# A change to a kernel

A Trainium2 kernel in Tile. Each change is traced through the code before it is run; then its result is given, and at the end why.

## The inputs

From the reference program:

~~~python
D_MODEL = 1024
BATCH = 1
SEQ = 512
DEPTH = 2
CHUNK = 64
N_A = DEPTH // 2
N_B = DEPTH - N_A
HGRN_EXPAND = 128
HGRN_HEADS = D_MODEL // 128
HGRN_FDIM = HGRN_HEADS * HGRN_EXPAND
HGRN_VDIM = D_MODEL // HGRN_HEADS
DIFF_HEADS = D_MODEL // 128
DIFF_HEAD_DIM = D_MODEL // DIFF_HEADS // 2
Q_BLOCK = 128
REL_BUCKETS = 32
REL_MAX_DIST = 128
D_FF = 4 * D_MODEL
EPS = 1e-6
NEG_INF = -1e30
DEPTH_2 = 1
MEM_LEN = 256
ATTN_HEADS = 16
ATTN_KV_HEADS = 4
HEAD_DIM = 64
WINDOW = 128
BLOCK = 128
SSD_EXPAND = 2
D_INNER = SSD_EXPAND * D_MODEL
SSD_HEAD_DIM = 64
SSD_HEADS = D_INNER // SSD_HEAD_DIM
SSD_GROUPS = 8
D_STATE = 128
CONV_K = 5
CHUNK_2 = 128
X_HEADS = 4
X_HEAD_DIM = 128
D_FF_2 = 4 * D_MODEL
Q_W = ATTN_HEADS * HEAD_DIM
KV_W = ATTN_KV_HEADS * HEAD_DIM
BC_W = SSD_GROUPS * D_STATE
XBC_W = D_INNER + 2 * BC_W
DT_W = 2 * SSD_HEADS
GATE_W = 2 * D_MODEL
OFF_K = Q_W
OFF_V = OFF_K + KV_W
OFF_Z = OFF_V + KV_W
OFF_XBC = OFF_Z + D_INNER
OFF_DT = OFF_XBC + XBC_W
def setup_inputs(seed=0):
    out = dict(first_inputs(seed))
    for name, value in second_inputs(seed + 1).items():
        if name != "x":
            out[name + "_2"] = value
    return out
def setup_inputs(seed=0):
    import zlib
    import numpy as np
    out = dict(_drawn_inputs(seed))
    spreads = {}
    factors = {'b_norm_pre': 3.893,
     'norm_mix_2': 7.063,
     'attn_sink_2': 8.0,
     'conv_b_2': 8.0,
     'd_skip_2': 8.0,
     'ssd_norm_2': 8.0,
     'norm_cross_2': 8.0,
     'norm_mem_2': 8.0,
     'norm_ffn_2': 4.789,
     'norm_final_2': 2.932}
    for name, (base, spread) in spreads.items():
        noise = np.random.default_rng([zlib.crc32(name.encode()), seed]).standard_normal(out[name].shape)
        drawn = base * np.exp(spread * noise) if base else spread * noise
        out[name] = __import__('jax').numpy.asarray(drawn.astype(out[name].dtype))
    for name, factor in factors.items():
        out[name] = (out[name] * factor).astype(out[name].dtype)
    return out
~~~

## The kernel

This version passes the check below. Parts that the changes do not touch are left out, as marked.

~~~python
import math
from contextlib import ExitStack
import numpy as np
import concourse.bass as bass
import concourse.tile as tile
from concourse import mybir
F32 = mybir.dt.float32
F32R = mybir.dt.float32r
U8 = mybir.dt.uint8
AF = mybir.ActivationFunctionType
ALU = mybir.AluOpType
AX = mybir.AxisListType
PSUM = bass.MemoryType.PSUM
DRAM = bass.MemoryType.DRAM
P = 128
S = 512
D = 1024
NT = 4
EPS = 1e-6
BIG = 1e30
def shape_constants():
    s = np.arange(P)[:, None]
# ... lines 23 to 26 left out
        same = (s // (2 * b)) == (t // (2 * b))
# ... lines 28 to 48 left out
def vw(ap, off, dims):
    return bass.AP(tensor=ap.tensor, offset=ap.offset + off, ap=[list(ap.ap[0])] + [list(x) for x in dims])
def dr(ap, off, dims):
    return bass.AP(tensor=ap.tensor, offset=ap.offset + off, ap=[list(x) for x in dims])
class Weights:
    def __init__(s, nc, raw_p, spl_p, specs, live, raws):
        s.nc, s.raw_p, s.spl_p, s.specs, s.live, s.raws = nc, raw_p, spl_p, specs, live, raws
        s.half = [(i, j) for i, sp in enumerate(specs) for j in range(s._parts(sp))]
        s.first = []
        n = 0
        for sp in specs:
            s.first.append(n)
            n += s._parts(sp)
        s.first.append(n)
        s.raw, s.hl = {}, {}
        s.n_dma = s.n_spl = s.n_get = 0
    @staticmethod
    def _parts(sp):
        return max(1, sp[1] // 4)
    def _dma(s, q):
# ... lines 69 to 71 left out
        raw = s.raw_p.tile([P, 1024], F32, tag="raw", name="raw")
# ... lines 73 to 82 left out
        s.raw[q] = v
    def _split(s, q):
        i, j = s.half[q]
        name, nk, cols = s.specs[i][:3]
        gain = s.specs[i][3] if len(s.specs[i]) > 3 else None
        w = sum(c[3] for c in cols)
        r = s.raw.pop(q)
        kp = min(4, nk)
        hl = s.spl_p.tile([P, 2, kp * w], F32R, tag="hl", name="hl")
        h = hl[:, 0].rearrange("p (k n) -> p k n", k=kp)
        l = hl[:, 1].rearrange("p (k n) -> p k n", k=kp)
        if gain is None:
            s.nc.scalar.activation(out=h, in_=r, func=AF.Copy)
            eng = s.nc.gpsimd if name in s.on_pool else s.nc.vector
            eng.tensor_tensor(out=l, in0=r, in1=h.bitcast(F32), op=ALU.subtract)
        else:
            for k in range(4):
                g = s.gain(gain, 4 * j + k)
                s.nc.scalar.activation(out=h[:, k], in_=r[:, k], func=AF.Copy, scale=g)
                s.nc.vector.scalar_tensor_tensor(out=l[:, k], in0=r[:, k], scalar=g, in1=h[:, k].bitcast(F32),
                                                 op0=ALU.mult, op1=ALU.subtract)
        s.hl.setdefault(i, []).append((h, l))
    def ahead(s, i):
        n = s.first[-1]
        while s.n_spl < n and s.n_spl < s.first[i] + s.live:
            s._loads()
            s._split(s.n_spl)
            s.n_spl += 1
        s._loads()
    def _loads(s):
        while s.n_dma < s.first[-1] and s.n_dma < s.n_spl + s.raws:
            s._dma(s.n_dma)
            s.n_dma += 1
    def get(s, name, hold=None):
        i = s.n_get
        assert s.specs[i][0] == name, (s.specs[i][0], name)
        s.n_get += 1
        s.ahead(i if hold is None else hold)
        assert len(s.hl[i]) == s._parts(s.specs[i]), name
        r = s.hl.pop(i)
        return [(h[:, k], l[:, k]) for h, l in r for k in range(h.shape[1])]
class Work:
    def __init__(s, t, words):
        s.t, s.words = t, words
        s.phase()
    def phase(s):
        s.pos, s.tags = 0, {}
    def top(s, words, i):
        return s.t[:, s.words - (i + 1) * words:s.words - i * words]
    def get(s, tag, words, bufs=1):
        if tag not in s.tags:
            s.tags[tag] = [s.pos, words, bufs, 0]
            s.pos += words * bufs
            assert s.pos <= s.words, (tag, s.pos, s.words)
        e = s.tags[tag]
        assert e[1] == words and e[2] == bufs
        o = e[0] + (e[3] % bufs) * words
        e[3] += 1
        return s.t[:, o:o + words]
def together(*works, until=None):
    works = list(works)
    while works:
        for w in list(works):
            try:
                mark = next(w)
            except StopIteration:
                mark = until
            if mark == until and (until or w.gi_frame is None):
                works.remove(w)
def body(ctx, tc, I, out, dbg=None, stop=None):
    nc = tc.nc
    dbg = dbg or {}
    pool = lambda name, bufs, **k: ctx.enter_context(tc.tile_pool(name=name, bufs=bufs, **k))
    const = pool("const", 1)
    fix = pool("fix", 1)
    raw_p = pool("raw", 3)
    spl_p = pool("spl", 6)
    sm = pool("sm", 6)
    ps_m = pool("ps_m", 3, space=PSUM)
    ps_s = pool("ps_s", 5, space=PSUM)
    drp = pool("drp", 1, space=DRAM)
    def PM():
        return ps_m.tile([P, 512], F32, tag="m", name="psm")
    def PS():
        return ps_s.tile([P, 512], F32, tag="s", name="pss")
    W = lambda n: I[n]
    awin, kvw, win = I["a_w_in"][0], I["w_kv"], I["w_in_2"][0]
    specs = []
    def ig(j):
        specs.append((f"i{j}", 8, [(awin, 0, 2048 + 256 * j, 256)]))
    def fq(h):
        specs.append((f"fq{h}", 8, [(awin, 0, 1024 + 128 * h, 128), (awin, 0, 128 * h, 128)]))
    def gg(j):
        specs.append((f"g{j}", 8, [(awin, 0, 3072 + 256 * j, 256)]))
    def full(name, ap, c0, n=256, gain=None):
        specs.append((name, 8, [(ap, 0, c0, n)], gain))
    def halfk(name, ap, k0, ncol=4):
        for u in range(ncol):
            specs.append((f"{name}{u}", 4, [(ap, k0, 256 * u, 256)]))
    def mlp_specs(pre, up, down):
        for q in range(4):
            for u in range(4):
                full(f"{pre}up{q}{u}", up, q * 1024 + u * 256)
            if q < 3:
                for u in range(4):
                    specs.append((f"{pre}dn{q}{u}", 8, [(down, q * 8, 256 * u, 256)]))
            else:
                halfk(f"{pre}dn3a", down, 24)
                halfk(f"{pre}dn3b", down, 28)
# ... lines 192 to 208 left out
    OFF_K, OFF_V, OFF_Z, OFF_X, OFF_DT, OFF_G = 1024, 1280, 1536, 3584, 7680, 7744
    wssd = I["w_ssd_branch_2"][0]
    def sxbc(g):
        full(f"sx{g}", win, OFF_X + 256 * g)
        specs.append((f"sbc{g}", 8, [(win, 0, OFF_X + 2048 + 128 * g, 128), (win, 0, OFF_X + 3072 + 128 * g, 128)]))
    def so3(g):
        for u in range(2):
            specs.append((f"so3{g}{u}", 2, [(wssd, 2 * g, 512 * u, 512)]))
    sxbc(0)
    full("dt", win, OFF_DT, 64)
    for g in range(8):
        full(f"sz{g}", win, OFF_Z + 256 * g)
        if g < 7:
            sxbc(g + 1)
        else:
            so3(6)
        if g in (2, 4, 6):
# ... lines 226 to 240 left out
    WT = Weights(nc, raw_p, spl_p, specs, 6, 3)
    WT.on_pool = {"m0up00", "m0up01", "m1up00", "m1up01", "sx0", "sbc0", "xq0", "xq1", "m2up00", "m2up01"}
    h = fix.tile([P, NT, D], F32, name="h")
    ACC = fix.tile([P, NT * D], F32, name="ACC")
    acc = ACC.rearrange("p (t d) -> p t d", t=NT)
    XTh = fix.tile([P, 8, S], F32R, name="XTh")
    XTl = fix.tile([P, 8, S], F32R, name="XTl")
    UAh = fix.tile([P, 4, S], F32R, name="UAh")
    UAl = fix.tile([P, 4, S], F32R, name="UAl")
    ident = const.tile([P, P], F32, name="ident")
# ... lines 251 to 255 left out
    eps = const.tile([P, 1], F32, name="eps")
    nc.vector.memset(eps, EPS)
    one = const.tile([P, 1], F32, name="one")
    nc.vector.memset(one, 1.0)
    masks = const.tile([P, 8, P], U8, name="masks")
    def colof(nm, k):
        c = col[nm] + k
        return COL[:, c:c + 1]
    st = {}
    def open_b():
        st["ctx"] = ExitStack()
        bp = st["ctx"].enter_context(tc.tile_pool(name="bp", bufs=1))
        ev = st["ctx"].enter_context(tc.tile_pool(name="ev", bufs=2))
        st["UBh"] = bp.tile([P, 4, S], F32R, name="UBh")
        st["UBl"] = bp.tile([P, 4, S], F32R, name="UBl")
        st["GP"] = bp.tile([P, D], F32, name="GP")
        st["ev"] = ev
        WW = 8448
        st["wk"] = Work(bp.tile([P, WW], F32, name="WK"), WW)
    open_b()
    ctx.callback(lambda: st["ctx"].close())
    g_first = st["GP"]
    nc.gpsimd.dma_start(g_first, dr(I["a_norm_pre"], 0, [[0, P], [1, D]]))
    def uk(k):
        if k < 4:
            return UAh[:, k], UAl[:, k]
        return st["UBh"][:, k - 4], st["UBl"][:, k - 4]
    def xk(k):
        return XTh[:, k], XTl[:, k]
    def mm3(ps, a, b, first, last):
        nc.tensor.matmul(ps, a[0], b[0], start=first, stop=False)
        nc.tensor.matmul(ps, a[0], b[1], start=False, stop=False)
        nc.tensor.matmul(ps, a[1], b[0], start=False, stop=last)
    def split(dst, src, scale=None):
        hi, lo = dst
        if scale is None:
            nc.scalar.activation(out=hi, in_=src, func=AF.Copy)
            nc.vector.tensor_tensor(out=lo, in0=src, in1=hi.bitcast(F32), op=ALU.subtract)
        else:
            nc.scalar.activation(out=hi, in_=src, func=AF.Copy, scale=scale)
            nc.vector.scalar_tensor_tensor(out=lo, in0=src, scalar=scale, in1=hi.bitcast(F32), op0=ALU.mult, op1=ALU.subtract)
    def rstd(ss, n, width):
        sd = sm.tile([P, 8], F32, tag="sd", name="sd")[:, :width]
        nc.scalar.activation(out=sd, in_=ss, func=AF.Sqrt, scale=1.0 / n, bias=eps)
        r = sm.tile([P, 8], F32, tag="rr", name="rr")[:, :width]
        nc.vector.reciprocal(out=r, in_=sd)
        return r
    def ev_y():
        return st["ev"].tile([P, D], F32, tag="y", name="y")
    def norm_places(first, n):
        top = st["wk"].top
        st["junk"] = top(1024, first)
        ys = [top(1024, first + 1 + i) for i in range(n)]
        st["i"] = 0
        def y():
            st["i"] += 1
            i = st["i"] % (n + 2)
            return ys[i] if i < n else ev_y()
        st["y"] = y
    def ssq(src):
        ss = sm.tile([P, 8], F32, tag="ss", name="ss")[:, :1]
        nc.scalar.activation(out=st["junk"], in_=src, func=AF.Square, accum_out=ss)
        return ss
    def gains(*aps):
        out = []
        for i, ap in enumerate(aps):
            g = st["wk"].top(1024, i)
            nc.gpsimd.dma_start(g, dr(ap, 0, [[0, P], [1, D]]))
            out.append(g)
        return out
    def norm_T(t, src, gain, dst):
        r = rstd(ssq(src), D, 1)
        y = st["y"]()
        if gain is None:
            nc.vector.tensor_scalar(out=y, in0=src, scalar1=r, scalar2=None, op0=ALU.mult)
        else:
            nc.vector.scalar_tensor_tensor(out=y, in0=src, scalar=r, in1=gain, op0=ALU.mult, op1=ALU.mult)
        for kb in range(2):
            ps = PS()
            for j in range(4):
                k = kb * 4 + j
                nc.tensor.transpose(ps[:, j * P:(j + 1) * P], y[:, k * P:(k + 1) * P], ident)
            dh, dl = dst(kb)
            tk = slice(t * P, (t + 1) * P)
            split((dh[:, :, tk], dl[:, :, tk]), ps.rearrange("p (k n) -> p k n", k=4))
    def XB(kb):
        return XTh[:, 4 * kb:4 * kb + 4], XTl[:, 4 * kb:4 * kb + 4]
    def feat(w, src, evac, n_k=8, width=S):
        for n in range(2):
            ps = PM()
            for k in range(n_k):
                wh, wl = w[k]
                c = slice(n * P, (n + 1) * P)
                mm3(ps[:, :width], (wh[:, c], wl[:, c]), src(k), k == 0, k == n_k - 1)
            evac(n, ps[:, :width])
    def feat_first(ws, src, evacs):
        pss = [[(PM if i == 0 else PS)() for n in range(2)] for i, _ in enumerate(ws)]
        for hf in range(2):
            for w, pp in zip(ws, pss):
                for n in range(2):
                    for k in range(8):
# ... lines 357 to 360 left out
                        mm3(pp[n][:, tk], (wh[:, c], wl[:, c]), (xh[:, tk], xl[:, tk]), k == 0, k == 7)
        for pp, ev in zip(pss, evacs):
            for n in range(2):
                ev(n, pp[n])
    def tok(w, src, evac, n_k=8, tiles=NT):
        for t in range(0, tiles, 2):
            ps = PM()
            for j in range(2):
                o = ps[:, j * 256:(j + 1) * 256]
                tk = slice((t + j) * P, (t + j + 1) * P)
                for k in range(n_k):
                    xh, xl = src(k)
                    mm3(o, (xh[:, tk], xl[:, tk]), w[k], k == 0, k == n_k - 1)
            evac(slice(t, t + 2), ps.rearrange("p (a b) -> p a b", a=2))
# ... lines 375 to 389 left out
    def add_to(dst, ps, first):
        if first:
            nc.vector.tensor_copy(out=dst, in_=ps)
        else:
            nc.vector.tensor_tensor(out=dst, in0=ps, in1=dst, op=ALU.add)
    def load_gp(ap):
        nc.scalar.dma_start(st["GP"], dr(ap, 0, [[0, P], [1, D]]))
    def post_norm(t):
        ss = ssq(acc[:, t])
        nc.gpsimd.tensor_tensor(out=acc[:, t], in0=acc[:, t], in1=st["GP"], op=ALU.mult)
        r = rstd(ss, D, 1)
        nc.vector.scalar_tensor_tensor(out=h[:, t], in0=acc[:, t], scalar=r, in1=h[:, t], op0=ALU.mult, op1=ALU.add)
    def dump(name, ap, t):
        if name in dbg:
            nc.sync.dma_start(dbg[name][t * P:(t + 1) * P, :], ap)
    def mlp(pre, post, after):
        wk = st["wk"]
        wk.phase()
        first = {}
        def up_evac(u):
            def f(n, ps):
                i = u * 2 + n
                rl = wk.get("rl", 512, 3)
                nc.scalar.activation(out=rl, in_=ps, func=AF.Relu)
                sq = wk.get("sq", 512, 3)
                nc.vector.tensor_tensor(out=sq, in0=rl, in1=ps, op=ALU.mult)
                split(uk(i), sq)
            return f
        for q in range(4):
            us = 0
            if q == 0:
                i0 = WT.n_get
                ws = [WT.get(f"{pre}up00"), WT.get(f"{pre}up01", hold=i0)]
                feat_first(ws, xk, [up_evac(0), up_evac(1)])
                us = 2
            for u in range(us, 4):
                feat(WT.get(f"{pre}up{q}{u}"), xk, up_evac(u))
            if q < 3:
                for u in range(4):
                    def ev(t, ps, u=u, q=q):
                        if post:
                            add_to(acc[:, t, u * 256:(u + 1) * 256], ps, q == 0)
                        else:
                            add_to(h[:, t, u * 256:(u + 1) * 256], ps, False)
                    tok(WT.get(f"{pre}dn{q}{u}"), uk, ev)
            else:
                dst = acc if post else h
                for u in range(4):
                    tok(WT.get(f"{pre}dn3a{u}"), uk,
                        lambda t, ps, u=u: add_to(dst[:, t, u * 256:(u + 1) * 256], ps, False), n_k=4)
                last_rows(f"{pre}dn3b", lambda k: uk(k + 4),
                          lambda t, up, ps: add_to(dst[:, t, up * 512:(up + 1) * 512], ps, False), after)
    norm_places(0, 2)
    for t in range(NT):
        norm_T(t, h[:, t], g_first, XB)
    load_gp(I["a_norm_post"][0])
    rows = [("a_lb", 0, 8), ("a_gate_norm", 0, 1), ("b_subln", 0, 1), ("ssd_norm_2", 0, 16), ("b_norm_pre", 0, 8),
            ("kv_norm", None, 8)]
    col = {}
    n_rows = sum(r[2] for r in rows)
    ROWS = st["ev"].tile([P, D], F32, tag="y", name="y")[:n_rows, :P]
    o = 0
    for nm, i, n in rows:
        src = I[nm] if i is None else I[nm][i]
        nc.scalar.dma_start(ROWS[o:o + n], src.rearrange("(k p) -> k p", p=P))
        col[nm] = o
        o += n
    COL = const.tile([P, n_rows], F32, name="COL")
    WT.gain = lambda nm, k: COL[:, col[nm] + k:col[nm] + k + 1]
    ps = PS()
    nc.tensor.transpose(ps[:, :n_rows], ROWS, ident[:n_rows, :n_rows])
    nc.scalar.activation(out=COL, in_=ps[:, :n_rows], func=AF.Copy)
    y = st["ev"].tile([P, D], F32, tag="y", name="y")
    nc.scalar.dma_start(y, I["c_masks"].rearrange("p a b -> p (a b)"))
    nc.vector.tensor_copy(out=masks, in_=y.rearrange("p (a b) -> p a b", a=8))
    wk = st["wk"]
    lbt = const.tile([P, 4, 8], F32, name="lbt")
    a0 = COL[:, col["a_lb"]:col["a_lb"] + 8]
    e_, p_, lb, oml = (lbt[:, i] for i in range(4))
    nc.vector.tensor_tensor(out=e_, in0=a0, in1=a0, op=ALU.subtract)
    nc.scalar.activation(out=e_, in_=e_, func=AF.Exp)
    nc.vector.reciprocal(out=p_, in_=e_)
    nc.vector.tensor_tensor(out=p_, in0=e_, in1=p_, op=ALU.mult)
    nc.vector.tensor_tensor(out=lb, in0=p_, in1=p_, op=ALU.subtract)
    nc.vector.tensor_scalar(out=oml, in0=lb, scalar1=-1.0, scalar2=1.0, op0=ALU.mult, op1=ALU.add)
    def tables():
        band = const.tile([P, 384], F32, name="band")
        nc.scalar.dma_start(band, I["c_band"])
        CW = const.tile([P, 192], F32, name="CW")
        ev = st["ev"]
        for i in range(2):
            y = ev.tile([P, D], F32, tag="y", name="y")
            n = 96
            if i == 0:
                nc.scalar.dma_start(y[:n, :P], I["conv_w_2"][0, 0:3].rearrange("j (k p) -> (j k) p", p=P))
            else:
                nc.scalar.dma_start(y[:64, :P], I["conv_w_2"][0, 3:5].rearrange("j (k p) -> (j k) p", p=P))
                nc.scalar.dma_start(y[64:96, :P], I["conv_b_2"][0].rearrange("(k p) -> k p", p=P))
            ps = PS()
            nc.tensor.transpose(ps[:, :n], y[:n, :P], ident[:n, :n])
            nc.scalar.activation(out=CW[:, i * 96:(i + 1) * 96], in_=ps[:, :n], func=AF.Copy)
        dtb = const.tile([64, 1], F32, name="dtb")
        nc.scalar.dma_start(dtb, dr(I["dt_bias_2"], 0, [[1, 64], [1, 1]]))
        Aneg = const.tile([64, 1], F32, name="Aneg")
        nc.scalar.dma_start(Aneg, dr(I["a_log_2"], 0, [[1, 64], [1, 1]]))
        nc.scalar.activation(out=Aneg, in_=Aneg, func=AF.Exp)
        nc.vector.tensor_scalar(out=Aneg, in0=Aneg, scalar1=-1.0, scalar2=None, op0=ALU.mult)
        Dsk = const.tile([P, 32], F32, name="Dsk")
        nc.scalar.dma_start(Dsk, dr(I["d_skip_2"], 0, [[0, P], [1, 32]]))
        sink = const.tile([P, 16], F32, name="sink")
        nc.scalar.dma_start(sink, dr(I["attn_sink_2"], 0, [[0, P], [1, 16]]))
        nsink = const.tile([P, 16], F32, name="nsink")
        nc.vector.tensor_scalar(out=nsink, in0=sink, scalar1=-1.0, scalar2=None, op0=ALU.mult)
        y = ev.tile([P, D], F32, tag="y", name="y")
        nc.scalar.dma_start(y[:, 0:256], dr(I["b_lambda"], 0, [[0, P], [1, 256]]))
        lam4 = const.tile([P, 4], F32, name="lam4")
        for i in range(2):
            nc.vector.scalar_tensor_tensor(out=y[:, 256:320], in0=y[:, i * 128:i * 128 + 64], scalar=1.0, in1=y[:, i * 128 + 64:i * 128 + 128],
                                           op0=ALU.mult, op1=ALU.mult, accum_out=lam4[:, i:i + 1])
        nc.scalar.activation(out=lam4[:, 0:2], in_=lam4[:, 0:2], func=AF.Exp)
        lam_init = 0.8 - 0.6 * math.exp(-0.3)
        mlam, subc = lam4[:, 2:3], lam4[:, 3:4]
        nc.vector.tensor_tensor(out=mlam, in0=lam4[:, 1:2], in1=lam4[:, 0:1], op=ALU.subtract)
        nc.vector.tensor_scalar(out=mlam, in0=mlam, scalar1=-lam_init, scalar2=None, op0=ALU.add)
        nc.vector.tensor_scalar(out=subc, in0=colof("b_subln", 0), scalar1=1.0 - lam_init, scalar2=None, op0=ALU.mult)
        y = ev.tile([P, D], F32, tag="y", name="y")
        nc.scalar.dma_start(y[:32, 0:640], I["c_onehot"])
        nc.scalar.dma_start(y[:32, 640:656], I["rel_bias"])
        biasD = drp.tile([16, 640], F32, name="biasD")
        y2 = ev.tile([P, D], F32, tag="y", name="y")
        for c0, c1 in ((0, 512), (512, 640)):
            ps = PS()
            nc.tensor.matmul(ps[:16, :c1 - c0], y[:32, 640:656], y[:32, c0:c1], start=True, stop=True)
            nc.scalar.activation(out=y2[:16, c0:c1], in_=ps[:16, :c1 - c0], func=AF.Copy)
        nc.scalar.dma_start(biasD, y2[:16, 0:640])
        biasR = drp.tile([16, P * 641], F32, name="biasR")
        for m in range(16):
            nc.gpsimd.dma_start(dr(biasR, m * P * 641, [[641, P], [1, 640]]), dr(biasD, m * 640, [[0, P], [1, 640]]))
        return band, CW, dtb, Aneg, Dsk, sink, nsink, mlam, subc, biasR
    def hgrn_v(j):
        b = (j % 2) * 2048
        return ACC[:, b:b + 1024].rearrange("p (t n) -> p t n", t=NT)
    def hgrn_g(j):
        b = (j % 2) * 2048 + 1024
        return ACC[:, b:b + 1024].rearrange("p (t n) -> p t n", t=NT)
    def hgrn_head(hd, Z, G):
        j, vo = hd // 2, (hd % 2) * P
        v, sg = hgrn_v(j)[:, :, vo:vo + P], hgrn_g(j)[:, :, vo:vo + P]
        F, H = Z[:, 0:512], Z[:, 512:1024]
        PT = wk.get("PT", 512, 2)
        PT4 = PT.rearrange("p (c l) -> p c l", c=4)
        def scores():
            ps = PS()
            for c in range(4):
                tk = slice(c * P, (c + 1) * P)
                nc.tensor.matmul(ps[:, tk], H[:, tk], F[:, tk], start=True, stop=True)
            return ps.rearrange("p (c l) -> p c l", c=4)
        ps = scores()
        yield
        nc.vector.tensor_tensor(out=PT4, in0=ps, in1=vw(ident, 0, [[0, 4], [1, P]]), op=ALU.mult)
        nc.vector.tensor_tensor(out=F, in0=F, in1=G, op=ALU.mult)
        G2 = wk.get("G2", 256, 2)
        cur, oth = G, G2
        PO = st["ev"].tile([P, D], F32, tag="y", name="PO")
        for li, b in enumerate((1, 2, 4, 8, 16, 32, 64, 128)):
            nb = S // (2 * b)
            if b < 128:
                ps = scores()
            else:
                psf = PS()
                for c in range(2):
                    nc.tensor.matmul(psf[:, c * P:(c + 1) * P], H[:, 2 * c * P:(2 * c + 1) * P],
                                     F[:, (2 * c + 1) * P:(2 * c + 2) * P], start=True, stop=True)
            yield
            z = vw(Z, b, [[512 - b, 2], [2 * b, nb], [1, b]])
            g = vw(cur, 0, [[1, 2], [2, nb], [0, b]])
            if b < 128:
                nc.vector.copy_predicated(PT4, vw(masks, li * P, [[0, 4], [1, P]]), ps)
                nc.vector.tensor_tensor(out=z, in0=z, in1=g, op=ALU.mult)
                gg = vw(cur, 0, [[2, nb], [1, 2]])
                nc.vector.tensor_tensor(out=oth[:, :nb], in0=gg[:, :, 0], in1=gg[:, :, 1], op=ALU.mult)
                cur, oth = oth, cur
            else:
                nc.vector.tensor_tensor(out=z, in0=z, in1=g, op=ALU.mult)
                nc.tensor.matmul(psf[:, 256:512], H[:, 0:P], F[:, 256:512], start=True, stop=True)
                ps2 = PS()
                nc.tensor.matmul(ps2[:, 0:256], H[:, P:2 * P], F[:, 256:512], start=True, stop=True)
                nc.scalar.activation(out=PO[:, 0:512], in_=psf, func=AF.Copy)
                nc.scalar.activation(out=PO[:, 512:768], in_=ps2[:, 0:256], func=AF.Copy)
        yield "levels"
        diag = lambda c: PT[:, c * P:(c + 1) * P]
        off = {(0, 1): 0, (2, 3): 128, (0, 2): 256, (0, 3): 384, (1, 2): 512, (1, 3): 640}
        po = PS()
        for t in range(NT):
            for s_ in range(t + 1):
                lh = diag(t) if s_ == t else PO[:, off[s_, t]:off[s_, t] + P]
                nc.tensor.matmul(po[:, t * P:(t + 1) * P], lh, v[:, s_], start=s_ == 0, stop=s_ == t)
        yield
        y = st["ev"].tile([P, D], F32, tag="y", name="y")
        ss = sm.tile([P, 8], F32, tag="ss", name="ss")[:, :4]
        nc.scalar.activation(out=y[:, :512], in_=po, func=AF.Square)
        nc.vector.tensor_reduce(out=ss, in_=y[:, :512].rearrange("p (t n) -> p t n", t=4), axis=AX.X, op=ALU.add)
        r = rstd(ss, P, 4)
        y2 = y[:, 512:1024]
        for t in range(NT):
            nc.vector.scalar_tensor_tensor(out=y2[:, t * P:(t + 1) * P], in0=po[:, t * P:(t + 1) * P], scalar=r[:, t:t + 1],
                                           in1=sg[:, t], op0=ALU.mult, op1=ALU.mult)
        yield
        pt = PS()
        for t in range(NT):
            nc.tensor.transpose(pt[:, t * P:(t + 1) * P], y2[:, t * P:(t + 1) * P], ident)
        split(uk(hd), pt, colof("a_gate_norm", 0))
        yield
    wk.phase()
    for j in range(4):
        v, sg = hgrn_v(j), hgrn_g(j)
        def g_evac(t, ps):
            nc.scalar.activation(out=sg[:, t], in_=ps, func=AF.Sigmoid)
            nc.vector.tensor_tensor(out=sg[:, t], in0=sg[:, t], in1=ps, op=ALU.mult)
        def values_gates():
            tok(WT.get(f"i{j}"), xk, lambda t, ps: nc.scalar.activation(out=v[:, t], in_=ps, func=AF.Copy))
            tok(WT.get(f"g{j}"), xk, g_evac)
        if j == 0:
            values_gates()
        heads = []
        for hh in range(2):
            hd = 2 * j + hh
            Z = wk.get("Z", 1024, 4)
            G = wk.get("G", 512, 4)
            def fq_evac(n, ps):
                if n == 0:
                    H = Z[:, 512:1024]
                    nc.scalar.activation(out=G, in_=ps, func=AF.Sigmoid)
                    nc.scalar.activation(out=H, in_=ps, func=AF.Sigmoid, scale=-1.0)
                    nc.vector.tensor_scalar(out=G, in0=G, scalar1=oml[:, hd:hd + 1], scalar2=lb[:, hd:hd + 1], op0=ALU.mult, op1=ALU.add)
                    nc.vector.tensor_scalar(out=H, in0=H, scalar1=oml[:, hd:hd + 1], scalar2=None, op0=ALU.mult)
                else:
                    F = Z[:, 0:512]
                    nc.scalar.activation(out=F, in_=ps, func=AF.Sigmoid)
                    nc.vector.tensor_tensor(out=F, in0=F, in1=ps, op=ALU.mult)
            feat(WT.get(f"fq{hd}"), xk, fq_evac)
            heads.append(hgrn_head(hd, Z, G))
        if j > 0:
            together(*heads, until="levels")
            values_gates()
        together(*heads)
        if j == 0:
            band, CW, dtb, Aneg, Dsk, sink, nsink, mlam, subc, biasR = tables()
    for u in range(4):
        tok(WT.get(f"aoa{u}"), uk, lambda t, ps: add_to(acc[:, t, u * 256:(u + 1) * 256], ps, True), n_k=4)
    wk.phase()
    gn = gains(I["mlp_norm_pre"][0])
    norm_places(1, 3)
    def after0(t):
        post_norm(t)
        dump("h0", h[:, t], t)
        norm_T(t, h[:, t], gn[0], XB)
    last_rows("aob", lambda k: uk(k + 4), lambda t, up, ps: add_to(acc[:, t, up * 512:(up + 1) * 512], ps, False), after0)
    load_gp(I["mlp_norm_post"][0])
    if stop == "hgrn":
        return
    def after1(t):
        post_norm(t)
        dump("h1", h[:, t], t)
        norm_T(t, h[:, t], None, XB)
    norm_places(0, 3)
    mlp("m0", True, after1)
    if stop == "mlp0":
        return
    wk.phase()
    lam_init = 0.8 - 0.6 * math.exp(-0.3)
    def q_place(n):
        return ACC[:, n * 512:(n + 1) * 512] if n < 6 else st["GP"][:, (n - 6) * 512:(n - 5) * 512]
    def bq_evac(u):
        return lambda n, ps: nc.scalar.activation(out=q_place(2 * u + n), in_=ps, func=AF.Copy, scale=-0.125)
    def diff_head(hd, kT, v, place):
        qT = q_place(hd)
        Gm = []
        for m in range(2):
            G = wk.get("Gm", 512, 4)
            nc.gpsimd.dma_start(G, dr(biasR, (2 * hd + m) * P * 641 + 127, [[640, P], [1, 512]]))
            nc.gpsimd.memset(G[0:64, 448:512], BIG)
            Gm.append(G)
        po = PS()
        se = sm.tile([P, 8], F32, tag="se", name="se")[:, :4]
        mns = [sm.tile([P, 8], F32, tag="mn", name="mn", bufs=10) for i in range(NT)]
        ees = {}
        def weights(i):
            L, mn = (i + 1) * P, mns[i]
            pss = [PS()[:, :L] for m in range(2)]
            for m in range(2):
                r0 = slice(64 * m, 64 * m + 64)
                nc.tensor.matmul(pss[m], qT[r0, i * P:(i + 1) * P], kT[r0, :L], start=True, stop=True)
            ee = ees[i] = place()
            for m in range(2):
                e = ee[:, m * 512:m * 512 + L]
# ... lines 686 to 691 left out
        def values(i):
            L, ee = (i + 1) * P, ees[i]
            nc.vector.scalar_tensor_tensor(out=ee[:, :L], in0=ee[:, 512:512 + L], scalar=mns[i][:, 5:6], in1=ee[:, :L],
                                           op0=ALU.mult, op1=ALU.add)
            pt = PS()
            for j in range(i + 1):
                nc.tensor.transpose(pt[:, j * P:(j + 1) * P], ee[:, j * P:(j + 1) * P], ident)
            PT = wk.get("PT", 512, 2)
            nc.scalar.activation(out=PT[:, :L], in_=pt[:, :L], func=AF.Copy)
            for j in range(i + 1):
                nc.tensor.matmul(po[:, i * P:(i + 1) * P], PT[:, j * P:(j + 1) * P], v[:, j], start=j == 0, stop=j == i)
        for i in range(NT + 1):
            if i < NT:
                weights(i)
                yield
            if i:
                values(i - 1)
                yield
        y = place()
        ss = sm.tile([P, 8], F32, tag="ss", name="ss")[:, :4]
        nc.scalar.activation(out=y[:, :512], in_=po, func=AF.Square)
# ... lines 713 to 715 left out
        r = sm.tile([P, 8], F32, tag="rr", name="rr")[:, :4]
        nc.vector.reciprocal(out=r, in_=ss)
        y2 = y[:, 512:1024]
        for t in range(NT):
            nc.vector.tensor_scalar(out=y2[:, t * P:(t + 1) * P], in0=po[:, t * P:(t + 1) * P], scalar1=r[:, t:t + 1],
                                    scalar2=None, op0=ALU.mult)
        pt = PS()
        for t in range(NT):
            nc.tensor.transpose(pt[:, t * P:(t + 1) * P], y2[:, t * P:(t + 1) * P], ident)
        split(uk(hd), pt, subc)
        yield
    for j in range(4):
        ks = [wk.get("kT", 512, 4) for n in range(2)]
        k_evac = lambda n, ps: nc.scalar.activation(out=ks[n], in_=ps, func=AF.Copy)
        if j == 0:
            ws = [WT.get("bq0"), WT.get("bk0", hold=WT.n_get - 1)]
            feat_first(ws, xk, [bq_evac(0), k_evac])
        else:
            feat(WT.get(f"bq{j}"), xk, bq_evac(j))
            feat(WT.get(f"bk{j}"), xk, k_evac)
        v = wk.get("v", 1024, 2).rearrange("p (t n) -> p t n", t=NT)
        tok(WT.get(f"bv{j}"), xk, lambda t, ps: nc.scalar.activation(out=v[:, t], in_=ps, func=AF.Copy))
        if j < 3:
            spare = ACC[:, 3072:4096]
        else:
            spare = wk.get("v", 1024, 2)
        n_place = [0]
        def place():
            n_place[0] += 1
            return (ev_y, ev_y, lambda: wk.get("ee", 1024), lambda: spare)[n_place[0] % 4]()
        together(*[diff_head(2 * j + n, ks[n], v[:, :, n * P:(n + 1) * P], place) for n in range(2)])
    for u in range(4):
        tok(WT.get(f"boa{u}"), uk, lambda t, ps: add_to(acc[:, t, u * 256:(u + 1) * 256], ps, True), n_k=4)
    wk.phase()
    gn = gains(I["mlp_norm_pre"][1])
    norm_places(1, 3)
    def after2(t):
        if t == 0:
            load_gp(I["b_norm_post"][0])
        post_norm(t)
        dump("h2", h[:, t], t)
        norm_T(t, h[:, t], gn[0], XB)
    last_rows("bob", lambda k: uk(k + 4), lambda t, up, ps: add_to(acc[:, t, up * 512:(up + 1) * 512], ps, False), after2)
    load_gp(I["mlp_norm_post"][1])
    if stop == "diff":
        return
    def after3(t):
        post_norm(t)
        dump("h3", h[:, t], t)
        norm_T(t, h[:, t], gn[0], XB)
# ... lines 766 to 772 left out
    SW = 15616
    wk = Work(st["ctx"].enter_context(tc.tile_pool(name="sp", bufs=1)).tile([P, SW], F32, name="WS"), SW)
    st["wk"] = wk
    def tok64(tag):
        return wk.get(tag, 256).rearrange("p (c h) -> p c h", c=4)
    dtk, nb, dec, wst, ea = (tok64(n) for n in ("dtk", "nb", "dec", "wst", "ea"))
    dlt = wk.get("dlt", 128).rearrange("p (c h) -> p c h", c=4)
    aD = drp.tile([64, 512], F32, name="aD")
    def dt_stage():
        w = WT.get("dt")
        ps = PM()
        for k in range(8):
            mm3(ps[:64], w[k], xk(k), k == 0, k == 7)
        xa, xb = wk.get("x", 1024, 2), wk.get("x", 1024, 2)
        s1, s2, s3, onesr = xa[:64, 0:512], xa[:64, 512:1024], xb[:64, 0:512], xb[:64, 512:1024]
# ... lines 788 to 798 left out
        for c in range(4):
            tk = slice(c * P, (c + 1) * P)
            tot1 = sm.tile([P, 8], F32, tag="ss", name="tot1")[:, :1]
# ... lines 802 to 807 left out
        ps = PS()
        for c in range(4):
            tk = slice(c * P, (c + 1) * P)
            nc.tensor.transpose(ps[:, c * 64:(c + 1) * 64], s1[:, tk], ident[:64, :64])
            nc.tensor.transpose(ps[:, 256 + c * 64:256 + (c + 1) * 64], s3[:, tk], ident[:64, :64])
        nc.scalar.activation(out=dtk, in_=ps[:, 0:256].rearrange("p (c h) -> p c h", c=4), func=AF.Copy)
        atk = wk.get("z", 1024, 2)[:, 0:256].rearrange("p (c h) -> p c h", c=4)
        nc.scalar.activation(out=atk, in_=ps[:, 256:512].rearrange("p (c h) -> p c h", c=4), func=AF.Copy)
        nc.vector.tensor_scalar(out=nb, in0=dtk, scalar1=1e-37, scalar2=None, op0=ALU.max)
        nc.scalar.activation(out=nb, in_=nb, func=AF.Ln)
# ... lines 818 to 821 left out
        ps = PS()
# ... lines 823 to 832 left out
    def conv(dst, ps, ct):
        cw = lambda j: CW[:, j * 32 + ct:j * 32 + ct + 1]
        nc.scalar.activation(out=dst, in_=ps, func=AF.Identity, scale=cw(2), bias=cw(5))
        for j in (0, 1, 3, 4):
            d = j - 2
            o0, o1 = max(0, -d), S - max(0, d)
            nc.vector.scalar_tensor_tensor(out=dst[:, o0:o1], in0=ps[:, o0 + d:o1 + d], scalar=cw(j), in1=dst[:, o0:o1],
                                           op0=ALU.mult, op1=ALU.add)
        nc.scalar.activation(out=dst, in_=dst, func=AF.Silu)
    def bc64(ap):
        return vw(ap, 0, [list(ap.ap[1]), [0, 64]])
    h4 = lambda ap: ap.rearrange("p (h d) -> p h d", h=4)
    class Group:
        def __init__(s, g):
            s.g, s.hs = g, 4 * g
        def feats(s):
            g = s.g
            s.xs = [wk.get("xsT", 512, 2) for n in range(2)]
            s.Bf, s.Cf = wk.get("Bf", 512, 2), wk.get("Cf", 512, 2)
            ex = lambda n, ps: conv(s.xs[n], ps, 2 * g + n)
            eb = lambda n, ps: conv((s.Bf, s.Cf)[n], ps, 16 + 8 * n + g)
            if g == 0:
                ws = [WT.get("sx0"), WT.get("sbc0", hold=WT.n_get - 1)]
                feat_first(ws, xk, [ex, eb])
            else:
                feat(WT.get(f"sx{g}"), xk, ex)
                feat(WT.get(f"sbc{g}"), xk, eb)
        def gate(s):
            s.z = wk.get("z", 1024, 2).rearrange("p (c n) -> p c n", c=4)
            tok(WT.get(f"sz{s.g}"), xk, lambda t, ps: nc.scalar.activation(out=s.z[:, t], in_=ps, func=AF.Silu))
        def turn(s):
            s.x = wk.get("x", 1024, 2).rearrange("p (c n) -> p c n", c=4)
            s.Bt = wk.get("Bt", 512).rearrange("p (c n) -> p c n", c=4)
            for c in range(4):
                tk = slice(c * P, (c + 1) * P)
                ps = PS()
                for n in range(2):
                    nc.tensor.transpose(ps[:, n * P:(n + 1) * P], s.xs[n][:, tk], ident)
                nc.tensor.transpose(ps[:, 256:384], s.Bf[:, tk], ident)
                nc.scalar.activation(out=s.x[:, c], in_=ps[:, 0:256], func=AF.Copy)
                nc.scalar.activation(out=s.Bt[:, c], in_=ps[:, 256:384], func=AF.Copy)
        def step(s, di, c, prev):
            xw = wk.get("xw", 256, 2)
# ... lines 876 to 879 left out
            S_ = wk.get(f"S{di}", 256, 3)
            if prev is None:
                nc.scalar.activation(out=S_, in_=ps[:, 0:256], func=AF.Copy)
            else:
                for q in range(4):
                    sl = slice(q * 64, (q + 1) * 64)
# ... lines 886 to 888 left out
        def decays(s, c):
            g, hs = s.g, s.hs
            ab = s.ab[c] = wk.get("ab", 1024, 4)
            nc.gpsimd.dma_start(ab.rearrange("p (d l) -> p d l", d=8), dr(aD, g * 8 * 512 + c * P, [[0, P], [512, 8], [1, P]]))
            fw, T = h4(ab[:, 0:512]), h4(ab[:, 512:1024])
            nc.vector.tensor_tensor(out=T, in0=T, in1=vw(dlt[:, c, hs:hs + 4], 0, [[1, 4], [0, P]]), op=ALU.add)
            nc.vector.copy_predicated(T, vw(masks, 7 * P, [[0, 4], [1, P]]), fw)
            for q in range(4):
                nc.scalar.activation(out=T[:, q], in_=T[:, q], func=AF.Exp, bias=nb[:, c, hs + q:hs + q + 1])
            nc.vector.tensor_tensor(out=T, in0=T, in1=vw(s.cb, c * P, [[0, 4], [1, P]]), op=ALU.mult)
        def first(s):
# ... lines 900 to 902 left out
            cbd = sm.tile([P, 8], F32, tag="cbd", name="cbd")
# ... lines 904 to 910 left out
            s.sk = sm.tile([P, 4, 4], F32, tag="sk", name="sk", bufs=2)
# ... lines 912 to 920 left out
        def second(s):
            hs = s.hs
            s.ss = sm.tile([P, 8], F32, tag="ss", name="ss")[:, :4]
# ... lines 924 to 945 left out
        def third(s):
            z, g = s.z, s.g
            r = rstd(s.ss, 256, 4)
            pts = [PS(), PS()]
            for c in range(4):
                nc.vector.tensor_scalar(out=z[:, c], in0=z[:, c], scalar1=r[:, c:c + 1], scalar2=None, op0=ALU.mult)
                for n in range(2):
                    nc.tensor.transpose(pts[n][:, c * P:(c + 1) * P], z[:, c, n * P:(n + 1) * P], ident)
            for n in range(2):
                split(uk((2 * g + n) % 4), pts[n], colof("ssd_norm_2", 2 * g + n))
    def ssd_out(i):
        for u in range(4):
            tok(WT.get(f"so{i}{u}"), uk, lambda t, ps: add_to(acc[:, t, u * 256:(u + 1) * 256], ps, i == 0), n_k=4)
    def ssd_out_group(g):
        for u in range(2):
            w = WT.get(f"so3{g}{u}")
            for t in range(NT):
                ps = PM()
                tk = slice(t * P, (t + 1) * P)
                for k in range(2):
                    uh, ul = uk((2 * g + k) % 4)
                    mm3(ps, (uh[:, tk], ul[:, tk]), w[k], k == 0, k == 1)
                add_to(acc[:, t, u * 512:(u + 1) * 512], ps, False)
    G = [Group(g) for g in range(8)]
# ... lines 970 to 972 left out
    for g in range(8):
# ... lines 974 to 976 left out
        if g < 7:
            G[g + 1].feats()
        else:
            ssd_out_group(6)
        if g in (2, 4, 6):
# ... lines 982 to 990 left out
    wk = st["wk"]
# ... lines 992 to 995 left out
    def gk_evac(n, ps):
        nc.scalar.activation(out=kt[n], in_=ps, func=AF.Copy)
        for hf in range(2):
            nc.gpsimd.dma_start(ksw[n][64 * hf:64 * hf + 64], kt[n][64 - 64 * hf:128 - 64 * hf])
    feat(WT.get("gk"), xk, gk_evac)
    v = wk.get("v", 1024).rearrange("p (t n) -> p t n", t=NT)
    tok(WT.get("gv"), xk, lambda t, ps: nc.scalar.activation(out=v[:, t], in_=ps, func=AF.Copy))
    def gqa_pair(i, qT):
        po = PS()
        for p in range(2):
            hq = 2 * i + p
            kv = hq // 4
            kk = (kt if kv % 2 == p else ksw)[kv // 2]
            r0 = slice(64 * p, 64 * p + 64)
            A = st["ev"].tile([P, D], F32, tag="y", name="A")[:, :384]
            nc.vector.tensor_scalar(out=A, in0=band, scalar1=float(2.0 ** (-0.5 * (hq + 1))), scalar2=None, op0=ALU.mult)
            mn = sm.tile([P, 16], F32, tag="mg", name="mg")
# ... lines 1013 to 1029 left out
            for n in range(4):
# ... lines 1031 to 1036 left out
                PT = wk.get("PT", 384, 2)
                nc.scalar.activation(out=PT[:, :wd], in_=pt[:, :wd], func=AF.Copy)
                for j in range(hi - lo):
                    nc.tensor.matmul(po[r0, n * P:(n + 1) * P], v[:, lo + j, kv * 64:(kv + 1) * 64], PT[:, j * P:(j + 1) * P],
                                     start=j == 0, stop=j == hi - lo - 1)
                yield
        split(uk(i), po)
        yield
    for u in range(4):
        qs = [wk.get("qT", 512, 4) for n in range(2)]
        feat(WT.get(f"gq{u}"), xk, lambda n, ps: nc.scalar.activation(out=qs[n], in_=ps, func=AF.Copy, scale=-0.125))
        together(*[gqa_pair(2 * u + n, qs[n]) for n in range(2)])
        def gb_evac(t, ps):
            y = st["ev"].tile([P, D], F32, tag="y", name="y")[:, :512].rearrange("p (a b) -> p a b", a=2)
            nc.scalar.activation(out=y, in_=ps, func=AF.Tanh, scale=0.5)
            a = acc[:, t, u * 256:(u + 1) * 256]
            nc.vector.scalar_tensor_tensor(out=a, in0=y, scalar=1.0, in1=a, op0=ALU.add, op1=ALU.mult)
        tok(WT.get(f"gb{u}"), xk, gb_evac)
    wk.phase()
    ta = wk.get("ta", 4096).rearrange("p (t n) -> p t n", t=NT)
    for u in range(4):
        tok(WT.get(f"ga{u}"), xk,
            lambda t, ps: nc.scalar.activation(out=ta[:, t, u * 256:(u + 1) * 256], in_=ps, func=AF.Tanh, scale=0.5))
    def gate_add(t, c0, n, ps):
        y = st["ev"].tile([P, D], F32, tag="y", name="y")[:, :512]
        if n == 256:
            y = y.rearrange("p (a b) -> p a b", a=2)
        nc.vector.scalar_tensor_tensor(out=y, in0=ta[:, t, c0:c0 + n], scalar=1.0, in1=ps, op0=ALU.add, op1=ALU.mult)
        a = acc[:, t, c0:c0 + n]
        nc.vector.tensor_tensor(out=a, in0=a, in1=y, op=ALU.add)
    for u in range(4):
        tok(WT.get(f"gaa{u}"), uk, lambda t, ps: gate_add(t, u * 256, 256, ps), n_k=4)
    def after_gate(t):
        dump("merged", acc[:, t], t)
        for kb in range(2):
            ps = PS()
            for j in range(4):
                k = kb * 4 + j
                nc.tensor.transpose(ps[:, j * P:(j + 1) * P], acc[:, t, k * P:(k + 1) * P], ident)
            tk = slice(t * P, (t + 1) * P)
            ks = slice(kb * 4, kb * 4 + 4)
            split((XTh[:, ks, tk], XTl[:, ks, tk]), ps.rearrange("p (k n) -> p k n", k=4), 0.5)
# ... lines 1079 to 1089 left out
    KX = wk.get("KX", 1024).rearrange("p (h m) -> p h m", h=4)
    VX = wk.get("VX", 1024).rearrange("p (m n) -> p m n", m=2)
    for u in range(4):
        tok(WT.get(f"woa{u}"), xk, lambda t, ps: add_to(h[:, t, u * 256:(u + 1) * 256], ps, False), n_k=4)
    def after4(t):
        dump("h4", h[:, t], t)
        norm_T(t, h[:, t], gm[1], XB)
    last_rows("wob", lambda k: xk(k + 4), lambda t, up, ps: add_to(h[:, t, up * 512:(up + 1) * 512], ps, False), after4)
    for u in range(2):
        feat(WT.get(f"xk{u}"), mk, lambda n, ps: nc.scalar.activation(out=KX[:, 2 * u + n], in_=ps, func=AF.Copy), width=256)
    for u in range(2):
        tok(WT.get(f"xv{u}"), mk, lambda t, ps: nc.scalar.activation(out=VX[:, t, u * 256:(u + 1) * 256], in_=ps, func=AF.Copy),
            tiles=2)
    if stop == "mix":
        return
    QX = wk.get("QX", 2048).rearrange("p (h t) -> p h t", h=4)
    def xq_evac(u):
        return lambda n, ps: nc.scalar.activation(out=QX[:, 2 * u + n], in_=ps, func=AF.Copy, scale=-(128.0 ** -0.5))
    ws = [WT.get("xq0"), WT.get("xq1", hold=WT.n_get - 1)]
    feat_first(ws, xk, [xq_evac(0), xq_evac(1)])
    for hd in range(4):
        e = wk.get("ex", 1024, 1).rearrange("p (t m) -> p t m", t=4)
        mn = sm.tile([P, 16], F32, tag="mg", name="mg")
        pts = [PS(), PS()]
        for tp in range(2):
            ps = PS()
            for j in range(2):
                t = tp * 2 + j
                nc.tensor.matmul(ps[:, j * 256:(j + 1) * 256], QX[:, hd, t * P:(t + 1) * P], KX[:, hd], start=True, stop=True)
            nc.vector.tensor_reduce(out=mn[:, 2 * tp:2 * tp + 2], in_=ps.rearrange("p (t m) -> p t m", t=2), axis=AX.X, op=ALU.min)
            for j in range(2):
# ... lines 1121 to 1129 left out
        for m in range(2):
            PT = wk.get("PX", 512, 2)
            nc.scalar.activation(out=PT, in_=pts[m], func=AF.Copy)
            nc.tensor.matmul(po, VX[:, m, hd * P:(hd + 1) * P], PT, start=m == 0, stop=m == 1)
        split(uk(hd), po)
    gn = gains(I["norm_ffn_2"][0])
    norm_places(1, 2)
    def after5(t):
        dump("h5", h[:, t], t)
        norm_T(t, h[:, t], gn[0], XB)
    last_rows("xo", uk, lambda t, up, ps: add_to(h[:, t, up * 512:(up + 1) * 512], ps, False), after5)
    load_gp(I["norm_final_2"])
    if stop == "cross":
        return
    def after6(t):
        r = rstd(ssq(h[:, t]), D, 1)
        y = st["y"]()
        nc.vector.scalar_tensor_tensor(out=y, in0=h[:, t], scalar=r, in1=st["GP"], op0=ALU.mult, op1=ALU.mult)
        nc.sync.dma_start(out[0, t * P:(t + 1) * P, :], y)
    norm_places(0, 3)
    mlp("m2", False, after6)
def kernel_body(tc, I, out, dbg=None, stop=None):
    with ExitStack() as ctx:
        body(ctx, tc, I, out, dbg, stop)
_INS = ['x', 'a_norm_pre', 'a_norm_post', 'a_w_in', 'a_lb', 'a_gate_norm', 'a_w_out', 'kv_norm', 'w_kv', 'b_norm_pre',
# ... lines 1155 to 1158 left out
def kernel(**inputs):
# ... lines 1160 to 1164 left out
    arrays, I = {}, {}
    for n, a in host.items():
        arrays[f"in_{n}_dram"] = a
        I[n] = nc.dram_tensor(f"in_{n}_dram", a.shape, mybir.dt.from_np(a.dtype), kind="ExternalInput").ap()
    out = nc.dram_tensor("out_0_dram", (1, S, D), F32, kind="ExternalOutput").ap()
# ... lines 1170 to 1174 left out
~~~

## The check

Each version is built for the chip and then run in the instruction-level simulator with its race detector on. The run must end, and the outputs must be finite and agree with the reference within bounds. A version can fail by a data race, a semaphore race, a deadlock, NaN or inf, wrong values, a read of memory that it has not written, or a refusal by the build. The simulator fills memory that was never written with NaN and refuses most reads of bytes that still belong to an earlier tile. Tile gives a tile its slot at its first write; tiles of one tag take their slots in the order in which the code first writes them, while other ready work may be reordered; a deadlock over slots is found when the kernel is built.

## Change 1, to the kernel above

~~~diff
--- before.py
+++ after.py
@@ -146,8 +146,9 @@
             try:
                 mark = next(w)
             except StopIteration:
-                mark = until
-            if mark == until and (until or w.gi_frame is None):
+                works.remove(w)
+                continue
+            if until and mark == until:
                 works.remove(w)
 def body(ctx, tc, I, out, dbg=None, stop=None):
     nc = tc.nc
@@ -442,7 +443,6 @@
     norm_places(0, 2)
     for t in range(NT):
         norm_T(t, h[:, t], g_first, XB)
-    load_gp(I["a_norm_post"][0])
     rows = [("a_lb", 0, 8), ("a_gate_norm", 0, 1), ("b_subln", 0, 1), ("ssd_norm_2", 0, 16), ("b_norm_pre", 0, 8),
             ("kv_norm", None, 8)]
     col = {}
@@ -536,7 +536,7 @@
         j, vo = hd // 2, (hd % 2) * P
         v, sg = hgrn_v(j)[:, :, vo:vo + P], hgrn_g(j)[:, :, vo:vo + P]
         F, H = Z[:, 0:512], Z[:, 512:1024]
-        PT = wk.get("PT", 512, 2)
+        PT = wk.get("PT", 512, 2) if hd % 4 < 2 else st["GP"][:, (hd % 2) * 512:(hd % 2 + 1) * 512]
         PT4 = PT.rearrange("p (c l) -> p c l", c=4)
         def scores():
             ps = PS()
@@ -548,9 +548,8 @@
         yield
         nc.vector.tensor_tensor(out=PT4, in0=ps, in1=vw(ident, 0, [[0, 4], [1, P]]), op=ALU.mult)
         nc.vector.tensor_tensor(out=F, in0=F, in1=G, op=ALU.mult)
-        G2 = wk.get("G2", 256, 2)
+        G2 = wk.get("G2", 256, 4)
         cur, oth = G, G2
-        PO = st["ev"].tile([P, D], F32, tag="y", name="PO")
         for li, b in enumerate((1, 2, 4, 8, 16, 32, 64, 128)):
             nb = S // (2 * b)
             if b < 128:
@@ -573,6 +572,7 @@
                 nc.vector.tensor_tensor(out=z, in0=z, in1=g, op=ALU.mult)
                 nc.tensor.matmul(psf[:, 256:512], H[:, 0:P], F[:, 256:512], start=True, stop=True)
                 ps2 = PS()
+                PO = ev_y()
                 nc.tensor.matmul(ps2[:, 0:256], H[:, P:2 * P], F[:, 256:512], start=True, stop=True)
                 nc.scalar.activation(out=PO[:, 0:512], in_=psf, func=AF.Copy)
                 nc.scalar.activation(out=PO[:, 512:768], in_=ps2[:, 0:256], func=AF.Copy)
@@ -601,16 +601,16 @@
         split(uk(hd), pt, colof("a_gate_norm", 0))
         yield
     wk.phase()
-    for j in range(4):
+    def values_gates(j):
         v, sg = hgrn_v(j), hgrn_g(j)
         def g_evac(t, ps):
             nc.scalar.activation(out=sg[:, t], in_=ps, func=AF.Sigmoid)
             nc.vector.tensor_tensor(out=sg[:, t], in0=sg[:, t], in1=ps, op=ALU.mult)
-        def values_gates():
-            tok(WT.get(f"i{j}"), xk, lambda t, ps: nc.scalar.activation(out=v[:, t], in_=ps, func=AF.Copy))
-            tok(WT.get(f"g{j}"), xk, g_evac)
-        if j == 0:
-            values_gates()
+        tok(WT.get(f"i{j}"), xk, lambda t, ps: nc.scalar.activation(out=v[:, t], in_=ps, func=AF.Copy))
+        tok(WT.get(f"g{j}"), xk, g_evac)
+    values_gates(0)
+    before = []
+    for j in range(4):
         heads = []
         for hh in range(2):
             hd = 2 * j + hh
@@ -629,14 +629,16 @@
                     nc.vector.tensor_tensor(out=F, in0=F, in1=ps, op=ALU.mult)
             feat(WT.get(f"fq{hd}"), xk, fq_evac)
             heads.append(hgrn_head(hd, Z, G))
+        together(*heads, *before, until="levels")
+        before = heads
         if j > 0:
-            together(*heads, until="levels")
-            values_gates()
-        together(*heads)
-        if j == 0:
+            values_gates(j)
+        else:
             band, CW, dtb, Aneg, Dsk, sink, nsink, mlam, subc, biasR = tables()
+    together(*before)
     for u in range(4):
         tok(WT.get(f"aoa{u}"), uk, lambda t, ps: add_to(acc[:, t, u * 256:(u + 1) * 256], ps, True), n_k=4)
+    load_gp(I["a_norm_post"][0])
     wk.phase()
     gn = gains(I["mlp_norm_pre"][0])
     norm_places(1, 3)
~~~

### Trace

1. The diff in order.
 - `together`: a finished generator is removed at `StopIteration`; a yielding one is removed only at the `until` mark.
 - `load_gp(I["a_norm_post"][0])` moves from before `rows` to after the `aoa` loop; it touches `GP`.
 - `PT` in `hgrn_head`: `wk` tag "PT" for hd%4<2, otherwise halves of `GP`.
 - `G2` goes from 2 to 4 buffers of 256 words.
 - `PO` is taken by `ev_y()` at b=128 instead of before the level loop; pool `ev`, tag "y", 2 slots.
 - `values_gates` becomes a function of j, writing the ACC half j%2.
 - The j loop now runs the new heads to "levels" together with the tails of the previous pair. `tables()` runs after the levels of heads 0 and 1 but before their tails; the last tails run after the loop.

2. `together`. With `until=None`, old code removed a generator once `w.gi_frame is None`; new code removes it in the handler, and `for w in list(works)` iterates over a copy. With `until="levels"`, heads 0 and 1 leave at `yield "levels"`. A resumed head yields plain `None` three times and then ends by `StopIteration`, so it runs out fully. At j=1 the list is heads 2, 3, 0, 1; heads 0 and 1 finish in the fourth round. Control flow terminates.

3. Weight order. `get` asserts `s.specs[i][0] == name`. Before: i0, g0, fq0, fq1, then fq2, fq3, i1, g1, and so on. After: `values_gates(0)` gives i0, g0, then fq0, fq1; j=1 gives fq2, fq3, i1, g1. The last j gives fq6, fq7, i3, g3, then aoa0. The sequence is identical, so the unprinted part of the specs list needs no change.

4. Work space. Tags in this phase: Z 4*1024 = 4096, G 4*512 = 2048, PT 2*512 = 1024, G2 4*256 = 1024. The sum is 8192 words against WW = 8448, so 256 words are left and `assert s.pos <= s.words` holds. The first `get` of each tag fixes its position, and each call uses matching words and bufs.

5. Could PT in `GP` be overwritten? Heads 2 and 3 take `GP[:, 0:512]` and `GP[:, 512:1024]`; heads 6 and 7 do the same. Heads 2 and 3 finish in the `together` of j=2, before heads 6 and 7 write at j=3. Heads 4 and 5 take "PT" slots 0 and 1 (counters 2 and 3), whose earlier owners 0 and 1 ended at j=1. The old content, `g_first`, is read last by `norm_T` in the prologue. The moved `load_gp` comes after `together(*before)`, and `post_norm` needs it only in `after0`. The bytes are all written before they are read, and F32 in SBUF is legal for matmul, copy_predicated and tensor_tensor.

6. ACC halves. At j=2 `values_gates(2)` writes half 0, last read as v and sg by heads 0 and 1, whose tails were issued at j=1. At j=3 half 1 was read by heads 2 and 3, finished in the `together` of j=2. The tails of 6 and 7 come before the `aoa` loop writes acc. Z and G rotate by four; the printed tail after "levels" reads PT, PO, v and sg but neither Z nor G, so later writes of Z and G are safe in program order.

7. `ev` slots. `ev` is created with `bufs=2`, and `ev_y` returns tag "y", the same tag that `tables` names. Before the heads come ROWS and the mask staging tile, both with their last reads (transpose, tensor_copy) already written. Head 0 at b=128 writes `PO[:, 0:512]` and `PO[:, 512:768]` by ScalarE, and head 1 does likewise. Both then stop at `yield "levels"`. Slots: PO0 in one, PO1 in the other.

8. Who releases PO0? Its readers are the matmuls `lh = diag(t) if s_ == t else PO[:, off[s_, t]:off[s_, t] + P]` with t=1..3, in the tail. The old `together(*heads)` ran those tails before `tables()`. Now the code for j=0 is: `together(*heads, *before, until="levels")` with `before` empty, then `tables()`, and only in the `together` of j=1 the tails. So when `tables()` is written, PO0 and PO1 both have readers still to come.

9. First trip of `tables`. i=0: `y = ev.tile([P, D], F32, tag="y", name="y")`, first written by `nc.scalar.dma_start(y[:n, :P], ...)`. This is the third live tile of a two-slot tag. It needs PO0 or PO1 released, that is, all of that head's tail matmuls done.

10. Can the scheduler hoist the tail matmuls ahead of `tables`, since other ready work may be reordered? Their destination is `po = PS()`, tag "s", first written by the t=0 matmul. Tiles of a tag are first written in code order, and `tables` has its own `ps = PS()` earlier, first written by `nc.tensor.transpose(ps[:, :n], y[:n, :P], ident[:n, :n])`. That transpose reads the blocked y. Heads 2 and 3 also take "s" tiles between it and `po`. Five PSUM slots do not help, because the order of first writes is what blocks, not the number.

11. The chain closed: the DMA into tables' y waits for a slot of PO0 or PO1; the slot waits for tail matmuls into `po`; `po` may be first written only after tables' `ps`; that `ps` waits for y. Every edge is in printed code and none depends on timing. If head 1 were released instead of head 0, its `po` is still a later "s" tile, so the same ring stands.

12. Do the later trips show the same problem? At j=1, heads 0 and 1 reach their tails in rounds 1 to 4, while heads 2 and 3 take PO at about round 9, so the tail y tiles of 0 and 1 precede PO2. After j=1, `values_gates(1)` takes no "y" tile. From j=1 on, the two slots pass from PO pair to tail y pair to the next PO pair without a ring. Only the placement of `tables()` closes one.

13. Could late taking of PO have saved j=0? It leaves the slot at b=128, where `PO` is first written, and that is before `yield "levels"`, and `tables` comes after it.

14. Weighing. Arithmetic, weight order, ACC reuse, `GP` reuse and space all hold. The two-slot tag "y" held by PO0 and PO1 across `tables()`, joined with the order of tag "s", is certain on any schedule and would be met while the schedule is built. The forecast is a deadlock over slots.

Verdict before the run: it deadlocks (chance of passing: 4 in 100).

### Result

The version deadlocked.

~~~text
DeadlockException: Deadlock detected!
Tile y_750 (needed by I-751, InstDMACopy from kernel.py::484) is waiting for a slot of tag 'y' (without tag= or offset=, a tile's tag is its name) of pool 'ev' (bufs=2); all of that tag's slots are held by y_736, y_743.
Tile hl_1939 (needed by I-1940, InstActivation from kernel.py::95) is waiting for a slot of tag 'hl' (without tag= or offset=, a tile's tag is its name) of pool 'spl' (bufs=6); all of that tag's slots are held by hl_1442, hl_1448, hl_1716, hl_1722, hl_1827, hl_1832.
Tile raw_1942 (needed by I-1943, InstDMACopy from kernel.py::78) is waiting for a slot of tag 'raw' (without tag= or offset=, a tile's tag is its name) of pool 'raw' (bufs=3); all of that tag's slots are held by raw_1725, raw_1830, raw_1835.
Tile psm_1888 (needed by I-1889, InstMatmult from kernel.py::287) is waiting for a slot of tag 'm' of pool 'ps_m' (bufs=3); all of that tag's slots are held by psm_1727, psm_1777, psm_1837.
If the tiles on a line above must be live at the same time, raise bufs= for their tag or give some of them another tag.
  line 1172, in kernel: with tile.TileContext(nc, schedule_with_timeline_sim=True) as tc:
~~~

## Trying a fix

Steps 8 to 11 found this: y_750, written by the DMA I-751 in `tables()`, waits while y_736 and y_743, the `PO` tiles of heads 0 and 1, hold both `ev` slots. The hl_1939, raw_1942 and psm_1888 lines are likely stalls behind it.

~~~diff
--- before.py
+++ after.py
@@ -630,10 +630,10 @@
             feat(WT.get(f"fq{hd}"), xk, fq_evac)
             heads.append(hgrn_head(hd, Z, G))
+        if j == 0:
+            band, CW, dtb, Aneg, Dsk, sink, nsink, mlam, subc, biasR = tables()
         together(*heads, *before, until="levels")
         before = heads
         if j > 0:
             values_gates(j)
-        else:
-            band, CW, dtb, Aneg, Dsk, sink, nsink, mlam, subc, biasR = tables()
     together(*before)
     for u in range(4):
~~~

At j=0 the generators have not started when `tables()` now runs, so no `PO` is live, and its own y tiles have all their readers written before PO0. The tails of heads 0 and 1 still overlap the levels of heads 2 and 3. There, tag "s" holds at most two score tiles and two `po` tiles of five slots. Space and weight order stay unchanged. A second fault hidden by the deadlock is the remaining risk, and it looks small. Chance of passing: 90 in 100.

The patched version passed the check.

The run confirms that all change 1's other hunks hold beside the patch, though it tested none of them alone; the patched version was not run on a chip. The patch cures the fault: `tables()` takes its "y" tiles while no `PO` is live. It gives up the written place of `tables()` between the levels and the tails of heads 0 and 1, and keeps the tails beside the next pair's levels. The printed code shows no further place to mend.

## Why change 1 failed

The rule that decides the case is the one stated with the check: tiles of one tag are first written in the order in which the code writes them. Other ready work may be reordered, but it cannot take the tails' `po` ahead of the `ps` of `tables()`. The slot count comes from the code. Before the change, `together(*heads)` finished both tails, and with them the last reads of `PO`, before `tables()` was written.

On a chip. The build stops while the instructions are being ordered, so no program exists and nothing reaches a chip.

The trace in hindsight. The cause was reached in steps 8 to 11 and decided by step 8: "when `tables()` is written, PO0 and PO1 both have readers still to come". Steps 8 to 11 hold. Step 12's "about round 9" is round 10 by the printed yields (one before the levels, one in each of the eight levels, then `PO`), which changes nothing. The first result is consistent with step 10, that the tails are not hoisted ahead of `tables()`; its message does not print the tag "s" edge. The patched version keeps the `GP` halves for `PT`, the four `G2` buffers and the later `load_gp`, and its pass supports what steps 4 to 6 concluded. It also fits step 12, that the later trips close no ring.

To carry over. When generators are left suspended while holding tiles of a rotating tag, count those live tiles against `bufs` at every block that takes a tile of that tag before the generators resume. Where no slot is free, check whether their release needs a later tile of another tag of which the block also takes a tile, in work that waits for the missing slot. The order of first writes within that other tag then closes the ring.
